# A change to a kernel

A Trainium2 kernel in Tile. Each change is traced through the code before it is run; then its result is given, and at the end why.

## The inputs

From the reference program:

~~~python
D_MODEL = 1024
BATCH = 1
SEQ = 1024
DEPTH = 1
CHUNK = 64
LEFT_CHUNKS = 8
BAND = (LEFT_CHUNKS + 1) * CHUNK
ATT_HEADS = 8
ATT_HEAD_DIM = 64
ATT_WIDTH = ATT_HEADS * ATT_HEAD_DIM
MAX_REL_DIST = 128
SGU_CHUNK = 128
SGU_GROUPS = 4
SGU_WIDTH = 512
SGU_GROUP_DIM = SGU_WIDTH // SGU_GROUPS
N_BRANCHES = 2
IN_WIDTH = 3 * ATT_WIDTH + 2 * SGU_WIDTH + N_BRANCHES * D_MODEL
D_FF = -(-(8 * D_MODEL) // (3 * 256)) * 256
EPS = 1e-6
kernel_name = "hybrid_chunk_attn_sgu_block"
_first_inputs = setup_inputs
_narrow_inputs = setup_inputs
~~~

The reference program's inputs, by name, type and shape:

~~~text
x: float32 [1, 1024, 1024]
norm_mix: float32 [1, 1024]
w_in: float32 [1, 1024, 4608]
att_rel_bias: float32 [1, 8, 257]
sgu_norm_gain: float32 [1, 512]
sgu_norm_bias: float32 [1, 512]
sgu_w: float32 [1, 4, 128, 128]
sgu_b: float32 [1, 4, 128]
w_br_att: float32 [1, 512, 1024]
w_br_sgu: float32 [1, 512, 1024]
b_gate: float32 [1, 2, 1024]
w_out: float32 [1, 1024, 1024]
norm_ffn: float32 [1, 1024]
w_ffn_in: float32 [1, 1024, 5632]
w_ffn_out: float32 [1, 2816, 1024]
norm_final: float32 [1024]
~~~

## The kernel

This version passes the check below. Parts that the changes do not touch are left out, as marked.

~~~python
from contextlib import ExitStack
from itertools import chain
import numpy as np
import concourse.bass as bass
import concourse.tile as tile
from concourse import mybir
from concourse._compat import with_exitstack
from concourse.masks import make_identity
F32 = mybir.dt.float32
F32R = mybir.dt.float32r
AF = mybir.ActivationFunctionType
OP = mybir.AluOpType
P = 128
D = 1024
S = 1024
KB = D // P
HALF = 512
NT = S // P
HEADS = 8
DH = 64
PAIRS = HEADS // 2
BANDT = 5
GROUPS = 4
DFF = 2816
# ... lines 25 to 35 stand in the diff
SUM_AT, SPREAD_AT = 12, 8
EPS = 1e-6
NEG = -1e30
GELU_A = 0.044715
GELU_C = 0.7978845608028654
@with_exitstack
def encoder_block(ctx: ExitStack, tc: tile.TileContext, xT, w_in, w_v, w_vs, w_att, w_sgu, w_out,
                  w_ffn_in, w_ffn_out, rel, sgu_wT, sgu_rows, sgu_b, vecs, out):
    nc = tc.nc
    PSUM = bass.MemoryType.PSUM
    const = ctx.enter_context(tc.tile_pool(name="const", bufs=1))
    slots = ctx.enter_context(tc.tile_pool(name="slots", bufs=36))
    wpool = ctx.enter_context(tc.tile_pool(name="wpool", bufs=2))
    tmps = ctx.enter_context(tc.tile_pool(name="tmps", bufs=4))
    small = ctx.enter_context(tc.tile_pool(name="small", bufs=4))
    dram = ctx.enter_context(tc.tile_pool(name="dram", bufs=1, space=bass.MemoryType.DRAM))
    mixer = ctx.enter_context(ExitStack())
    more = mixer.enter_context(tc.tile_pool(name="more", bufs=4))
    ps_d = ctx.enter_context(tc.tile_pool(name="ps_d", bufs=2, space=PSUM))
    banks = ctx.enter_context(ExitStack())
    ps_w = banks.enter_context(tc.tile_pool(name="ps_w", bufs=1, space=PSUM))
    ctx.enter_context(tc.manual_schedule())
    def slot(name, shape=(P, S), dt=F32, pool=slots):
        return pool.tile(list(shape), dt, name=name, tag="slot")
    def tmp(name):
        return tmps.tile([P, HALF], F32, name=name, tag="tmp")
    halves = (slice(0, HALF), slice(HALF, S))
# ... lines 63 to 68 left out
    def wide_ps(name, tag, shape=(P, S)):
        if psum["wide"] is None:
# ... lines 71 to 73 left out
    def block(name, src, cols, keep=None, lo_engine=None):
        units.append(dict(name=name, src=src, cols=cols, keep=keep, lo_engine=lo_engine))
        return units[-1]
    state = {"dma": 0, "split": 0, "current": None, "due": None}
    def two_slots(name, pool=slots):
        return [slot(f"{name}_{part}", dt=F32R, pool=pool) for part in ("hi", "lo")]
    def hi_lo_slot(name):
        t = slot(name, (P, 2, HALF), F32R)
        return t[:, 0], t[:, 1]
    def weight_parts(name, pool=wpool):
        return [pool.tile([P, D], F32R, name=f"{name}_{part}", tag=part) for part in ("hi", "lo")]
    def dma_to(n):
        while state["dma"] < min(n, len(units)):
            u = units[state["dma"]]
            u["raw"] = wpool.tile([P, u["cols"]], F32, name=u["name"] + "_raw", tag="raw")
            nc.sync.dma_start(u["raw"], u["src"])
            state["dma"] += 1
    def split_unit(step):
        u = units[state["split"]]
        dma_to(state["split"] + 1)
        u["hi"], u["lo"] = (u["keep"] or weight_parts)(u["name"])
        u["hi"], u["lo"] = u["hi"][:, :u["cols"]], u["lo"][:, :u["cols"]]
        for a in range(0, u["cols"], step):
            hi, lo, raw = (u[part][:, a:min(a + step, u["cols"])] for part in ("hi", "lo", "raw"))
            nc.scalar.copy(hi, raw)
            yield 1
            (u["lo_engine"] or nc.gpsimd).tensor_tensor(out=lo, in0=raw, in1=hi.bitcast(F32), op=OP.subtract)
            yield 1
        state["split"] += 1
        state["current"] = None
    def split_to(n):
        while state["split"] < min(n, len(units)):
            drain(state["current"] or split_unit(D))
    def split_some():
        if state["current"] is None and state["split"] < min(state["due"], len(units)):
            state["current"] = split_unit(HALF)
        if state["current"] is not None:
            next(state["current"], 0)
    def split_soon(n):
        if state["due"] is None:
# ... lines 114 to 116 left out
    def begin(u):
        n = units.index(u)
# ... lines 119 to 121 left out
    def split(dst, src, lo_engine=None):
        hi, lo = dst
        nc.scalar.copy(hi, src)
        (lo_engine or nc.gpsimd).tensor_tensor(out=lo, in0=src, in1=hi.bitcast(F32), op=OP.subtract)
    def passes(u, k, rhs):
        hi, lo = rhs
        wh, wl = u["hi"][:, k * P:(k + 1) * P], u["lo"][:, k * P:(k + 1) * P]
        return ((wh, hi), (wh, lo), (wl, hi))
    def half_unit(u, rhs, s, ps):
        kc = len(rhs)
        for k in range(kc):
            for i, (w, x) in enumerate(passes(u, k, rhs[k])):
                nc.tensor.matmul(ps, w, x[:, s], start=k == 0 and i == 0, stop=k == kc - 1 and i == 2)
                yield
    def put_low(low):
        engine, lo, src, hi = low.pop(0)
        engine.tensor_tensor(out=lo, in0=src, in1=hi, op=OP.subtract)
    def multiply(ps, weights, blocks, first):
        wh, wl = weights
        last = len(blocks) - 1
        for k, (hi, lo) in enumerate(blocks):
            ws = slice(k * P, (k + 1) * P)
            for n, (w, x) in enumerate(((wh, hi), (wh, lo), (wl, hi))):
                nc.tensor.matmul(ps, w[:, ws], x, start=first and k == 0 and n == 0, stop=k == last and n == 2,
                                 skip_group_check=True)
    pending = []
    def late_ops(keep, n=None):
        while len(pending) > keep and n != 0:
            if next(pending[0], 0) == 0:
                pending.pop(0)
            elif n is not None:
                n -= 1
    def dense(u, rhs, evac):
        begin(u)
        for half in range(2):
            ps = dense_ps(f"{u['name']}_{half}")
            s = slice(half * HALF, (half + 1) * HALF)
            late_ops(1)
            yield from half_unit(u, rhs, s, ps)
            if half:
                split_soon(units.index(u) + 3)
            ops = evac(half, s, ps)
            if ops is not None:
                pending.append(ops)
    def take(gen, n):
        for _ in range(n):
            if next(gen, 0) == 0:
                return
    def drain(*gens):
        for g in gens:
            for _ in g:
                pass
    qw, kw, uw = {}, {}, {}
    for j in range(PAIRS):
        qw[j] = block(f"wq{j}", w_in[j], D)
        kw[j] = block(f"wk{j}", w_in[4 + j], D)
        if j == 0:
            vw = [block(f"wv{i}", w_v[i], D, keep=two_slots, lo_engine=nc.vector if i >= 2 else None) for i in range(4)]
        for g in {1: (0,), 2: (1,), 3: (2, 3)}.get(j, ()):
            uw[g] = block(f"wu{g}", w_in[8 + g], D)
    gw, bw = [], {}
    for b, wb in enumerate((w_att, w_sgu)):
        for j in range(KB):
            if b == 0 and j < 2:
                gw.append(block(f"wg{j}", w_in[12 + KB * j], D))
            bw[b, j] = block(f"wb{b}_{j}", wb[j], HALF)
            if b == 0 and j == 1:
                vsw = [block(f"wvs{i}", w_vs[i], D, keep=lambda n, i=i: two_slots(n, late if i < 3 else slots)) for i in range(4)]
# ... lines 190 to 198 left out
    def inverse_rms(name, ss, n):
# ... lines 200 to 202 left out
        nc.vector.tensor_scalar(a, ss, 1.0 / D, EPS, op0=OP.mult, op1=OP.add)
        return newton(y, a, t)
    def newton(y, a, t):
# ... lines 206 to 208 left out
        nc.vector.scalar_tensor_tensor(y, t, 1.5, y, op0=OP.add, op1=OP.mult)
        return y
    def sum_features(name, acc, n, tag="v"):
        ps = wide_ps(name, tag, (P, HALF if tag == "v" else S))
        for i in range(n):
            nc.tensor.matmul(ps[:, i:i + 1], acc[:, i * P:(i + 1) * P], ones, start=True, stop=True)
# ... lines 215 to 219 left out
    acc = slot("acc")
    def load_x(k, parts=1):
        x.append(slot(f"x{k}"))
        xg.append((slot(f"xh{k}", dt=F32R), slot(f"xl{k}", dt=F32R)))
        for s in halves if parts == 2 else (slice(0, S),):
            nc.sync.dma_start(x[k][:, s], xT[k * P:(k + 1) * P, s])
            yield 1
            hi, lo = (part[:, s] for part in xg[k])
            nc.scalar.activation(hi, x[k][:, s], AF.Copy, scale=g_mix[:, k:k + 1])
            nc.vector.scalar_tensor_tensor(lo, x[k][:, s], g_mix[:, k:k + 1], hi.bitcast(F32),
                                           op0=OP.mult, op1=OP.subtract)
    def square_x(k):
        q = acc if k == 0 else slot(f"xq{k}")
# ... lines 233 to 236 left out
        if k:
            nc.vector.tensor_tensor(out=acc, in0=acc, in1=q, op=OP.add)
    def load_first(c0, c1):
        s = slice(c0 * P, c1 * P)
        for u in (qw[0], kw[0]):
            if c0 == 0:
                for part in ("raw", "hi", "lo"):
                    u[part] = wpool.tile([P, D], F32 if part == "raw" else F32R, name=u["name"] + part, tag=part)
            nc.sync.dma_start(u["raw"][:, s], u["src"][:, s])
        yield 1
        for u in (qw[0], kw[0]):
            hi, lo, raw = (u[part][:, s] for part in ("hi", "lo", "raw"))
            nc.scalar.copy(hi, raw)
            nc.gpsimd.tensor_tensor(out=lo, in0=raw, in1=hi.bitcast(F32), op=OP.subtract)
# ... lines 251 to 256 left out
    next(first_x)
    next(first_w)
    next(first_x)
    drain(first_w, first_x, load_x(1), load_first(2, 4))
    for k in range(2, KB):
        drain(load_x(k))
        square_x(k - 2)
        if k == 2:
            drain(load_first(4, KB))
            state["dma"] = state["split"] = 2
# ... lines 267 to 272 left out
    for _ in range(WAKE):
        nc.tensor.transpose(awake, ident, ident)
    first = [dense_ps("q0a"), dense_ps("q0b"), *(wide_ps(f"k0{n}", "v", (P, HALF)) for n in "ab")]
    for k in range(KB):
        of_k = [(i, half, n) for i in range(2) for n in range(3) for half in range(2)]
        for i, half, n in of_k if k else sorted(of_k, key=lambda x: x[1]):
            w, b = passes((qw, kw)[i][0], k, xg[k])[n]
            nc.tensor.matmul(first[2 * i + half], w, b[:, halves[half]], start=k == 0 and n == 0,
                             stop=k == KB - 1 and n == 2)
    def project(ps, pieces, t):
        for k in range(KB):
            u, i = pieces[k // 2], k % 2
            wh, wl = (u[part][:, i * HALF:(i + 1) * HALF] for part in ("hi", "lo"))
            hi, lo = (x[:, t * P:(t + 1) * P] for x in xg[k])
            for n, (a, b) in enumerate(((hi, wh), (hi, wl), (lo, wh))):
# ... lines 288 to 291 left out
    v = [slot(f"v{i}", (P, HEADS, 2, DH), F32R) for i in range(NT)]
    rstd = slot("rstd")
    rstd_tok = const.tile([P, NT], F32, name="rstd_tok")
    def head_operands(j):
        return {n: slot(f"{n}{j}", dt=F32R) for n in ("qa", "qb", "ka", "kb")}
    def head_evac(o, a, b, scale=None):
        def evac(half, s, ps):
            t = tmp("qkt")
            if scale is None:
# ... lines 301 to 304 left out
            nc.scalar.copy(o[a][:DH, s], t[:DH])
            yield 1
            nc.scalar.copy(o[b][DH:, s], t[DH:])
            yield 1
            nc.gpsimd.tensor_tensor(out=o[a][DH:, s], in0=t[:DH], in1=o[a][:DH, s].bitcast(F32), op=OP.subtract)
            nc.gpsimd.tensor_tensor(out=o[b][:DH, s], in0=t[DH:], in1=o[b][DH:, s].bitcast(F32), op=OP.subtract)
# ... lines 311 to 325 left out
    for t in range(NT):
# ... lines 327 to 331 left out
        elif t == 1:
# ... lines 333 to 336 left out
            for evac, tiles in ((q_evac(qk[0]), first[:2]), (k_evac(qk[0]), first[2:])):
                for half in range(2):
                    drain(evac(half, halves[half], tiles[half]))
            drain(turn_queries(0, 0))
        drain(matmuls)
# ... lines 342 to 364 left out
    def scores(i):
# ... lines 366 to 372 left out
        parts = 2 if nb == BANDT else 1
# ... lines 374 to 381 left out
        low, tot, inv = (small.tile([P, 1], F32, name=f"{n}{i}", tag=n) for n in ("low", "tot", "inv"))
# ... lines 383 to 403 left out
        hi = pairs[h][:, t % 2]
        lo = apool.tile([P, band], F32R, name=f"ptl{i}", tag="ptl")
# ... lines 406 to 409 left out
    def values(i):
        h, t = steps[i]
        e = live.pop(i)
        hi, lo = e["pt"]
# ... lines 414 to 426 left out
        first = [max(0, t + n - BANDT) for n in range(2)]
# ... lines 428 to 442 left out
    def put_values(i):
# ... lines 444 to 449 left out
        low = apool.tile([P, 2 * P], F32, name=f"low{i}", tag="low", bufs=1)[:DH]
# ... lines 451 to 472 left out
    gu = []
# ... lines 474 to 496 left out
    with tc.tile_pool(name="apool", bufs=2) as apool:
# ... lines 498 to 539 left out
        for s in halves:
            for j in range(PAIRS):
                split([x[:, s] for x in attT[j]], att[j][:, s], nc.gpsimd if j == 2 and s is halves[0] else nc.vector)
            drain(filler)
# ... lines 544 to 547 left out
    late = mixer.enter_context(tc.tile_pool(name="late", bufs=6))
    psum.update(dense=[(ps_d, "dense", 2)] * 2 + [(ps_w, "v", 2)] * 2, n=-1)
    vh = []
    rows = slot("rows", (P, 2, HALF))
# ... lines 552 to 555 left out
    def gate_values():
# ... lines 557 to 564 left out
        def gelu_end(t):
            y = vh[t // 2][:, t % 2]
            drain(rest.pop(t)(y))
# ... lines 568 to 580 left out
        for t in range(NT):
            ps = dense_ps(f"vs{t}")
            drain(project(ps, vsw, t))
# ... lines 584 to 586 left out
            drain(cubic())
# ... lines 588 to 593 left out
            if 2 < t < 5:
                after = units.index(vsw[-1]) + 1
# ... lines 596 to 607 left out
    def mix_positions(g):
        pair = sgu[g] = two_slots(f"sgu{g}")
# ... lines 610 to 612 left out
        for half in range(2):
            s = slice(half * HALF, (half + 1) * HALF)
            m = tmp("mixed")
            nc.vector.tensor_tensor(out=m.rearrange("p (n t) -> p n t", n=4), in0=mp[:, 4 * half:4 * half + 4],
                                    in1=mix[:, 1, g][:, None, :].to_broadcast([P, 4, P]), op=OP.add)
            nc.vector.scalar_tensor_tensor(m, m, 0.5, gu[g][:, s], op0=OP.mult, op1=OP.mult)
            split([d[:, s] for d in pair], m)
# ... lines 620 to 622 left out
    merged = [[None] * KB for _ in range(2)]
    def split_merged(half, js):
        for j in js:
            if merged[half][j - j % 2] is None:
                tiles = [slot(f"merged{part}{half}_{j}", (P, 2, HALF), F32R) for part in ("hi", "lo")]
                for n in range(2):
                    merged[half][j - j % 2 + n] = [t[:, n] for t in tiles]
            nc.scalar.copy(merged[half][j][0], of_branch(0, half, j))
        yield 1
        for j in js:
            hi, lo = merged[half][j]
            nc.vector.tensor_tensor(out=lo, in0=of_branch(0, half, j), in1=hi.bitcast(F32), op=OP.subtract)
    def branch_evac(b, j):
        def evac(half, s, ps):
            if j % 2 == 0:
                branch[b, half].append(slot(f"br{b}_{half}_{j}", (P, 2, HALF)))
            dst = of_branch(b, half, j)
            if j:
                nc.scalar.copy(dst, ps)
            else:
                nc.vector.tensor_tensor(out=dst, in0=ps, in1=early[b][:, s], op=OP.mult)
                if b:
                    sum_ = of_branch(0, half, 0)
                    nc.gpsimd.tensor_tensor(out=sum_, in0=sum_, in1=dst, op=OP.add)
        return evac
    right_m, xn, low_m = {}, [], []
    def at(k, half):
        return xn[k][half] if k == KB - 1 else xn[k][:, halves[half]]
    def put_m(name, k, src, tiles, n, engine=nc.vector):
        hi, lo = (t[:, n] for t in tiles)
        right_m.setdefault(name, []).append((hi, lo))
        nc.scalar.copy(hi, src)
        low_m.append((engine, lo, src, hi.bitcast(F32)))
        if len(low_m) > 1:
            put_low(low_m)
    def minus(dst, a, b):
        nc.vector.tensor_tensor(out=dst, in0=a, in1=b, op=OP.subtract)
    def gate_operands():
        raw, tiles = [], None
        for k in range(KB):
            raw.append(slot(f"xn{k}", pool=late if k < 6 else more))
            nc.sync.dma_start(raw[k], xT[k * P:(k + 1) * P, :])
        def norm(k, s):
            last = k == KB - 1
            dst = tmp("xn7")[:, :] if last and s == halves[1] else raw[k][:, s]
            nc.vector.scalar_tensor_tensor(dst, raw[k][:, s], g_mix[:, k:k + 1], rstd[:, s], op0=OP.mult, op1=OP.mult)
            return dst
        xn.append(norm(0, slice(0, S)))
        yield 1
        for k in range(KB):
            if k + 2 < KB:
                xn.append(norm(k + 1, slice(0, S)))
                yield 1
            elif k + 2 == KB:
                xn.append([norm(k + 1, s) for s in halves])
                yield 1
            name = "b11" if k < 4 else "b21"
            if k % 2 == 0:
                tiles = [slot(f"{name}{x}{k}", (P, 2, HALF), F32R) for x in "hl"]
            put_m(name, k, at(k, 0), tiles, k % 2, nc.gpsimd if k % 2 else nc.vector)
            yield 1
        for k in range(4):
            if k % 2 == 0:
                tiles = [slot(f"t1{x}{k}", (P, 2, HALF), F32R) for x in "hl"]
# ... lines 687 to 689 left out
        put_low(low_m)
# ... lines 691 to 702 left out
    def other_operands_m():
        tiles = []
        for k in range(4):
            tiles.append([slot(f"t23{x}{k}", (P, 2, HALF), F32R, pool=more if k == 0 and x == "h" else slots) for x in "hl"])
# ... lines 707 to 711 left out
        for k in range(4):
            tiles[k] = [slot(f"t4b22{x}{k}", (P, 2, HALF), F32R, pool=more if k == 3 else late) for x in "hl"]
# ... lines 714 to 717 left out
        put_low(low_m)
    for half, s in enumerate(halves):
        gate_of_first(0, s)
    ending = iter(())
    for j in range(KB):
        if j == 1:
            for n, _ in enumerate(dense(gw[1], xg, early_gate(1))):
                if n % 12 == 11:
                    split_to(units.index(vsw[n // 12]) + 1)
        for n, _ in enumerate(dense(bw[0, j], attT, branch_evac(0, j))):
            if n % 4 == 3:
                next(ending, 0)
        if j == 1:
            ending = gate_values()
            next(ending)
# ... lines 733 to 739 left out
    order_m = [(p[0], int(p[1])) for p in "11 12 21 61 51 71 22 41 31 62 13 52 72 23 42 32 63 53 73 33 43".split()]
    order_m += [(p, j) for j in range(4, KB) for p in "1625734"]
    moving = {"1": "b11", "2": "b21", "3": "b22", "4": "t4", "5": "t1", "6": "t2", "7": "t3"}
    bank_of = {"1": ("c1", True), "2": ("c1", False), "5": ("c3", True), "3": ("c3", False),
               "6": ("c2", True), "7": ("c2", False), "4": ("c2", False)}
    raws_m, parts_m, state_m = {}, {}, {"next": 0}
    live_m = {j: {} for j in range(1, KB)}
    def load_gate(b, j, half=None):
        if j < KB:
            src = w_in[12 + KB * b + j]
            if b:
                raws_m[b, j, half] = places[:, half]
                nc.sync.dma_start(raws_m[b, j, half], src[:, halves[half]])
            else:
                t = wpool.tile([P, D], F32, name=f"wg{b}_{j}", tag="raw")
                nc.sync.dma_start(t, src)
                raws_m[b, j, 0], raws_m[b, j, 1] = (t[:, s] for s in halves)
    def prepare_m(n):
        while state_m["next"] < min(n, len(order_m)):
            i = state_m["next"]
            p, j = order_m[i]
            if i % 2 == 0:
                parts_m[i // 2] = weight_parts(f"wm{i}")
            a11, a12, a21, a22 = (raws_m.get((b, j, half)) for b in range(2) for half in range(2))
# ... lines 764 to 766 left out
            if p == "6":
                live_m[j]["s3"] = combine(late.tile([P, HALF], F32, name=f"s3_{j}", tag="s3", bufs=1), OP.subtract, a11, a21)
                combine(a21, OP.add, a21, a22)
                src = combine(a11, OP.subtract, a21, a11)
            elif p == "3":
                src = combine(a12, OP.subtract, a12, a11)
            else:
                src = {"1": a11, "2": a12, "4": a22, "5": a21, "7": live_m.get(j, {}).get("s3")}[p]
            c = slice(i % 2 * HALF, (i % 2 + 1) * HALF)
            split([x[:, c] for x in parts_m[i // 2]], src, nc.vector if p in "67" else None)
            if p == "3":
                load_gate(0, j + 2)
            elif p in "54":
                load_gate(1, j + 1, int(p == "4"))
            state_m["next"] += 1
    def product_m(i):
        p, j = order_m[i]
        e = live_m[j]
        name, first = (f"p{p}", True) if p in "12" else bank_of[p]
        if first:
            e[name] = dense_ps(f"m{name}_{j}")
        multiply(e[name], [x[:, i % 2 * HALF:(i % 2 + 1) * HALF] for x in parts_m[i // 2]], right_m[moving[p]], first)
    def collect_m(i):
# ... lines 790 to 796 left out
        def whole():
            js = {2: (0, 1), 3: (2, 3), 5: (4, 5), 6: (6,), 7: (7,)}.get(j, ())
            if js:
                yield 1
                yield from split_merged(0, js)
                yield 1
                yield from split_merged(1, js)
        if p == "1":
            e["s"] = of_branch(1, j - 1, 0) if j < 3 else late.tile([P, HALF], F32, name=f"p1_{j}", tag="p1", bufs=1)
            nc.scalar.copy(e["s"], e["p1"])
        elif p == "2":
            x = tmp(f"ga{j}")
            op(vector, x, e["p2"], e["s"], OP.add)
# ... lines 810 to 813 left out
        elif p == "6":
            e["g"] = tmp(f"gb{j}")
            op(vector, e["g"], e["c2"], e["s"], OP.add)
        elif p == "5":
            e["m"] = tmp(f"gd{j}")
            op(vector, e["m"], e["c3"], e["s"], OP.add)
        elif p == "7":
            x = e["m"]
            op(vector, x, e["c2"], x, OP.add)
# ... lines 823 to 826 left out
        elif p == "3":
            x = e["g"]
            op(vector, x, e["c3"], x, OP.add)
# ... lines 830 to 833 left out
            yield 1
            op(vector, of_branch(0, 1, j), x, e["m"], OP.add)
        elif p == "4":
            x = tmp(f"gc{j}")
            op(vector, x, e["c2"], e["s"], OP.add)
            yield 1
            gate(1, x, x)
            yield 1
            op(vector, x, x, of_branch(1, 0, j), OP.mult)
            op(vector, of_branch(0, 0, j), x, of_branch(0, 0, j), OP.add)
            yield from whole()
    for j in range(KB):
        for n, _ in enumerate(dense(bw[1, j], sgu, branch_evac(1, j))):
            if n % 6 == 5:
                next(ending, 0)
        if j == KB - 2:
            places = slot("places", (P, 2, HALF), pool=more)
            load_gate(0, 1)
            load_gate(0, 2)
            load_gate(1, 1, 0)
            load_gate(1, 1, 1)
# ... lines 855 to 868 stand in the diff
        prepare_m(i + 3 + (i == 0))
        if (p, j) == ("2", KB - 1):
            load_w(0)
            load_w(1)
        if (p, j) == ("3", KB - 1):
            split_w(0)
        if (p, j) == ("4", KB - 1):
            load_w(2)
            split_w(1)
        product_m(i)
        for g in pending[:]:
            if next(g, 0) == 0:
                pending.remove(g)
        g = collect_m(i)
        if next(g, 0):
            pending.append(g)
        take(ending, (4, 3, 3, 3, 2, 2)[i] if i < 6 else 0)
    while pending:
        for g in pending[:]:
            if next(g, 0) == 0:
                pending.remove(g)
    mixer.close()
    ffn = ctx.enter_context(ExitStack())
    fpool = ffn.enter_context(tc.tile_pool(name="fpool", bufs=2))
    def ftmp(name):
        return fpool.tile([P, HALF], F32, name=name, tag="ftmp", bufs=6)
    h = []
    h_dram = dram.tile([KB, P, S], F32, name="h_dram")
    act_dram = dram.tile([FB, P, S], F32, name="act_dram")
    def add_squares(acc, x, first, engine):
        if first:
            nc.scalar.activation(acc, x, AF.Square)
            return
        q = tmp("sq")[:, :x.shape[1]]
        nc.scalar.activation(q, x, AF.Square)
        engine.tensor_tensor(out=acc, in0=acc, in1=q, op=OP.add)
    def residual(j):
        if j < KB:
            h.append(slot(f"h{j}"))
            nc.sync.dma_start(h[j], xT[j * P:(j + 1) * P, :])
    def operand(name):
        return [[slot(f"{name}{part}{i}", (P, 2, HALF), F32R) for i in range(2)] for part in "hl"]
    def put(name, k, src, lo_engine):
        split([x[k // 2][:, k % 2] for x in right[name]], src, lo_engine)
    right = {}
# ... lines 914 to 920 stand in the diff
        if f + 1 < AHEAD:
            order += [("5", f + 1), ("4", f)]
        elif f + 1 < FB:
            order += [("1", f + 1), ("4", f), ("2", f + 1)]
        else:
            order += [("4", f)]
# ... lines 927 to 934 stand in the diff
        if f < FB:
            load_raw(f, 0)
            load_raw(f, 1)
    def combine(name, op, x, y):
        t = fpool.tile([P, HALF], F32, name=name, tag="sum", bufs=3)
        nc.vector.tensor_tensor(out=t, in0=x, in1=y, op=op)
        return t
    def prepare_to(n):
        while state_f["next"] < min(n, len(order)):
            i = state_f["next"]
# ... lines 945 to 951 stand in the diff
                src = sums["s2"] = combine(f"s2_{f}", OP.subtract, sums["s1"], g0)
            elif p == "3":
                src = combine(f"s4_{f}", OP.subtract, g1, sums["s2"])
            elif p == "7":
# ... lines 956 to 975 stand in the diff
        x = h[j][:, halves[half]]
        if first:
            nc.scalar.activation(acc[half], x, AF.Square)
        else:
            q = tmp("sq")
# ... lines 981 to 987 stand in the diff
            nc.sync.dma_start(h_dram[j], h[j])
    def do_lazy(n):
        for _ in range(min(n, len(lazy))):
            lazy.pop(0)()
    banks_w = {}
    def product_w(j, half, ks=range(KB)):
        if ks[0] == 0:
            banks_w[j, half] = dense_ps(f"wo{j}_{half}")
        for k in ks:
            for n, (w, x) in enumerate(passes(parts_w[j], k, merged[half][k])):
                nc.tensor.matmul(banks_w[j, half], w, x, start=k == 0 and n == 0, stop=k == KB - 1 and n == 2,
                                 skip_group_check=True)
# ... lines 1000 to 1039 stand in the diff
            bc = dense_ps("bc2_0")
# ... lines 1041 to 1050 stand in the diff
        e = live.setdefault(f, {})
        name, first = bank_of[p]
        if first:
            e[name] = dense_ps(f"{name}_{f}")
        multiply(e[name], [x[:, i % 2 * HALF:(i % 2 + 1) * HALF] for x in parts[i // 2]],
                 [[x[k // 2][:, k % 2] for x in right[moving[p]]] for k in range(4)], first)
        if i % 2:
            del parts[i // 2]
    def store_act(f, half, x):
        nc.sync.dma_start(act_dram[f][:, halves[half]], x)
    def collect(i):
        p, f = order[i]
        e = live[f]
        if p == "1":
            if f < 2:
                e["sg"] = [ftmp(f"p1_{f}"), ftmp(f"g0_{f}")]
            else:
                t = slot(f"sg{f}", (P, 2, HALF))
                e["sg"] = [t[:, 0], t[:, 1]]
            nc.scalar.copy(e["sg"][0], e["c1"])
        elif p == "2":
            nc.scalar.activation(e["sg"][1], e["c1"], AF.Silu)
        elif p == "5":
            e["p15"] = ftmp(f"p15_{f}")
            nc.vector.tensor_tensor(out=e["p15"], in0=e["c3"], in1=e["sg"][0], op=OP.add)
        elif p == "6":
            e["g"] = tmp(f"g{f}")
            nc.vector.tensor_tensor(out=e["g"], in0=e["c2"], in1=e["sg"][0], op=OP.add)
        elif p == "3":
            nc.vector.tensor_tensor(out=e["g"], in0=e["c3"], in1=e["g"], op=OP.add)
            nc.scalar.activation(e["g"], e["g"], AF.Silu)
        elif p == "7":
            u = tmp(f"u1_{f}")
            nc.vector.tensor_tensor(out=u, in0=e["c2"], in1=e["p15"], op=OP.add)
            nc.vector.tensor_tensor(out=u, in0=u, in1=e["g"], op=OP.mult)
            store_act(f, 1, u)
        else:
            u = tmp(f"u0_{f}")
            nc.vector.tensor_tensor(out=u, in0=e["c2"], in1=e["sg"][0], op=OP.add)
            nc.vector.tensor_tensor(out=u, in0=u, in1=e["sg"][1], op=OP.mult)
            store_act(f, 0, u)
            del live[f]
    b12, t12, b22 = [], [], []
    def at(tiles, k):
        return tiles[k // 2][:, k % 2]
    def fill(tiles, name):
        tiles.extend(slot(f"{name}{i}", (P, 2, HALF)) for i in range(2))
    def other_operands(bc):
        low = []
# ... lines 1100 to 1106 stand in the diff
        fill(t12, "t12")
        right["t1"] = operand("t1")
        for k in range(4):
            normed(k, halves[1], bc, at(b12, k))
            nc.vector.tensor_tensor(out=at(t12, k), in0=at(b12, k), in1=at(exact, k), op=OP.subtract)
            put_later("t1", k, at(t12, k))
            yield 1
        fill(b22, "b22f")
        right["t2"] = operand("t2")
        for k in range(4):
            normed(4 + k, halves[1], bc, at(b22, k))
            nc.vector.tensor_tensor(out=at(t12, k), in0=at(b22, k), in1=at(t12, k), op=OP.subtract)
            put_later("t2", k, at(t12, k))
            yield 1
        right["b22"] = operand("b22")
        for k in range(4):
            put_later("b22", k, at(b22, k))
            yield 1
        for name, tiles, x, y in (("t3", b12, b22, b12), ("t4", exact[2:], exact[2:], t12)):
            right[name] = operand(name)
            for k in range(4):
                nc.vector.tensor_tensor(out=at(tiles, k), in0=at(x, k), in1=at(y, k), op=OP.subtract)
                put_later(name, k, at(tiles, k))
                yield 1
        put_low(low)
    order_g = [(0, r, p) for p, r in (("1", 0), ("1", 1), ("1", 2), ("2", 0), ("1", 3), ("2", 1), ("2", 2), ("2", 3))]
    order_g += [(c, r, p) for c in range(PARTS) for r in range(4) for p in ("1652734" if c else "65734")]
# ... lines 1134 to 1173 stand in the diff
    for i in range(last_pair - 5):
        prepare_to(i + 4)
# ... lines 1176 to 1191 stand in the diff
    staged, right_g, act = {}, {}, {}
    def stage_act(f):
        staged[f] = slot(f"stage{f}")
        nc.sync.dma_start(staged[f], act_dram[f])
    def operands_g(c):
        low = []
        one, two = ([staged.pop(6 * c + 3 * i + k) for k in range(3)] for i in range(2))
        x = {n: [t[:, halves[h]] for t in ts] for n, ts, h in
             (("b11", one, 0), ("b12", one, 1), ("b21", two, 0), ("b22", two, 1))}
        x.update(t1=x["b11"], t2=x["b11"], t3=x["b12"], t4=x["b21"])
        sums = dict(t1=("b12", "b11"), t2=("b22", "t1"), t3=("b22", "b12"), t4=("b21", "t2"))
        n = 0
        for name in ("b11", "t1", "t2", "b21", "t3", "b22", "t4") if c else ("b11", "b21", "t1", "t2", "t3", "b22", "t4"):
            right_g[c, name] = []
            for k in range(3):
                src = x[name][k]
                if name in sums:
                    y, z = (x[m][k] for m in sums[name])
                    nc.vector.tensor_tensor(out=src, in0=y, in1=z, op=OP.subtract)
                hi, lo = hi_lo_slot(f"{name}_{c}_{k}")
                right_g[c, name].append((hi, lo))
                nc.scalar.copy(hi, src)
                low.append((nc.vector if LOW_G[min(c, 1)][n] else nc.gpsimd, lo, src, hi.bitcast(F32)))
                n += 1
                if len(low) > 1:
                    put_low(low)
                yield 1
        put_low(low)
    parts_g, state_g = {}, {"next": 0}
    def prepare_g(n):
        while state_g["next"] < min(n, len(order_g)):
            i = state_g["next"]
            t = wpool.tile([P, D], F32R, name=f"g{i}", tag=("raw", "raw", "hi", "lo", "hi", "lo")[i % 6])
            nc.sync.dma_start(t[:, :2 * W3].bitcast(F32), g_dram[i])
            parts_g[i] = t[:, :W3], t[:, W3:2 * W3]
            state_g["next"] += 1
    banks_g = {}
    def product_g(i):
        c, r, p = order_g[i]
        name, first = bank_of[p]
        if first:
            banks_g[name, r] = dense_ps(f"{name}_{c}_{r}")
        multiply(banks_g[name, r], parts_g.pop(i), right_g[c, moving[p]], first)
    def collect_g(i):
        c, r, p = order_g[i]
        if p == "1" and c == 0:
            nc.scalar.copy(first_g[:, r], banks_g["c1", r])
            return
        name, row, half = {"1": ("c1", None, None), "2": ("c1", 0, 0), "5": ("c3", 1, 1), "3": ("c3", 0, 1),
                           "6": ("c2", 0, 1), "7": ("c2", 1, 1), "4": ("c2", 1, 0)}[p]
        dst = first_g[:, r] if p == "1" else h[2 * r + row][:, halves[half]]
        nc.vector.tensor_tensor(out=dst, in0=dst, in1=banks_g[name, r], op=OP.add)
        if p == "4" and c == PARTS - 1:
            for row, half in ((0, 1), (1, 1), (1, 0)):
                dst = h[2 * r + row][:, halves[half]]
                nc.gpsimd.tensor_tensor(out=dst, in0=dst, in1=first_g[:, r], op=OP.add)
    def split_act(f):
        act[f] = two_slots(f"act{f}")
        split(act[f], staged.pop(f), nc.vector)
    coming = iter(())
    for i in range(last_pair - 5, len(order)):
# ... lines 1253 to 1255 left out
        if order[i] == ("5", FB - 1):
            coming = operands_g(0)
        prepare_to(i + 5)
        product(i)
        prepare_g({("5", FB - 1): 4, ("3", FB - 1): 6}.get(order[i], 2 if i > last_pair else 0))
        collect(i)
        take(coming, 2 if order[i] in (("5", FB - 1), ("6", FB - 1), ("3", FB - 1)) else 1)
        if order[i] == ("7", FB - 1):
# ... lines 1264 to 1268 left out
    first_g = gpool.tile([P, 4, HALF], F32, name="first_g", tag="first")
    for j in range(0, KB, 2):
        nc.sync.dma_start(h_all[:, j:j + 2], h_dram[j:j + 2].rearrange("k p t -> p k t"))
    later = [i for i in range(8) if order_g[i][2] == "2"]
    for i, (c, r, p) in enumerate(order_g):
# ... lines 1274 to 1282 left out
        if 0 <= f < 6 and 6 * (c + 1) + f < FB:
# ... lines 1284 to 1287 left out
        elif n in (12, 15, 18, 21):
            split_act(6 * PARTS + (n - 12) // 3)
        take(coming, TAKE_G[i] if i < len(TAKE_G) else 1)
        if i == len(order_g) - 4:
            split_to(units.index(fo[0]) + 1)
    act = [act[f] for f in range(6 * PARTS, FB)]
    acc = slot("acc3")
# ... lines 1295 to 1297 left out
    def finish(i):
        a, b = token_parts[i]
        s = slice(a, b)
        n = (b - a) // P
        ps = wide_ps(f"ss3_{i}", "v")
        for t in range(n):
            ts = slice(t * P, (t + 1) * P)
            nc.tensor.matmul(ps[:, t:t + 1], acc[:, s][:, ts], ones, start=True, stop=False)
# ... lines 1306 to 1311 left out
        nc.scalar.copy(rstd, ps)
        yield 1
        for j in range(KB):
# ... lines 1315 to 1317 left out
            if j in (0, 2, 5, 7):
                j0 = {0: 0, 2: 1, 5: 3, 7: 6}[j]
                rows = out[j0 * P:(j + 1) * P, s]
                nc.sync.dma_start(rows.rearrange("(k p) t -> p k t", p=P), h_all[:, j0:j + 1, s])
            yield 1
    end = iter(())
    for i, (a, b) in enumerate(token_parts):
        s = slice(a, b)
        for j in range(KB):
            ps = dense_ps(f"last{i}_{j}")[:, :b - a]
            drain(half_unit(fo[j], act, s, ps))
            if i == 0 and j + 1 < KB:
                begin(fo[j + 1])
            nc.vector.tensor_tensor(out=h[j][:, s], in0=h[j][:, s], in1=ps, op=OP.add)
            if 1 < j:
                nc.vector.tensor_tensor(out=acc[:, s], in0=acc[:, s], in1=squares[i], op=OP.add)
            squares[i] = tmp(f"sq3_{i}_{j}")[:, :b - a] if j else acc[:, s]
            nc.scalar.activation(squares[i], h[j][:, s], AF.Square)
            nc.scalar.activation(h[j][:, s], h[j][:, s], AF.Copy, scale=g_fin[:, j:j + 1])
            if i:
                take(end, {2: 1, 4: 2, 5: 2, 6: 1}.get(j, 0))
        drain(end)
        end = finish(i)
    drain(end)
# ... lines 1342 to 1346 left out
def kernel(**inputs):
    import concourse.bacc as _bacc
    from concourse.bass_utils import run_bass_kernel_spmd as _run
# ... lines 1350 to 1352 left out
    arrays = {
# ... lines 1354 to 1360 left out
        "w_ffn_in": _blocks(a["w_ffn_in"][0]),
# ... lines 1362 to 1373 left out
    out = nc.dram_tensor("out", (D, S), F32, kind="ExternalOutput").ap()
# ... lines 1375 to 1378 left out
~~~

## The check

Each version is built for the chip and then run in the instruction-level simulator with its race detector on. The run must end, and the outputs must be finite and agree with the reference within bounds. A version can fail by a data race, a semaphore race, a deadlock, NaN or inf, wrong values, a read of memory that it has not written, or a refusal by the build. The simulator fills memory that was never written with NaN and refuses most reads of bytes that still belong to an earlier tile. Tile gives a tile its slot at its first write; tiles of one tag take their slots in the order in which the code first writes them, while other ready work may be reordered; a deadlock over slots is found when the kernel is built.

## Change 1, to the kernel above

~~~diff
--- before.py
+++ after.py
@@ -25,11 +25,11 @@
 FB = DFF // P
 PARTS = 3
 LAST = FB - 6 * PARTS
-TAKE_F = (0, 2, 1, 2, 0, 2, 3, 2, 2, 4, 2, 1)
+TAKE_F = (0, 0, 1, 1, 1, 1, 1, 1, 1, 1)
 TAKE_G = (0, 2, 1, 1, 1, 3, 2, 2, 2, 2, 2, 1, 1, 1, 1, 1, 1, 2, 1, 1, 2, 0, 3)
-POOL_LO = (0, 2, 6)
 VECTOR_LO = "1247"
-MAKE_FROM = 18
+MAKE_FROM = 32
+MADE, AHEAD = 4, 6
 LOW_G = ((0, 1, 1, 1, 0, 1, 0, 1, 1, 1, 0, 1, 0, 1, 1, 1, 0, 1, 0, 1, 1), (1, 0, 0, 0, 0, 1, 1, 0, 1, 0, 0, 1, 0, 0, 1, 0, 1, 1, 0, 0, 1))
 SHARES = (((4, 5), (4, 4)), ((4, 3), (4, 4)), ((4, 3), (6, 4)), ((4, 4), (3, 3)))
 WAKE = 18
@@ -855,14 +855,13 @@
             prepare_m(2)
     raws_w, parts_w = {}, {}
     def load_w(j):
-        pool = wpool if j in (0, 2) else fpool if j in (4, 6) else None
-        raws_w[j] = slot(f"wo{j}") if pool is None else pool.tile([P, D], F32, name=f"wo{j}", tag="raw")
+        raws_w[j] = slot(f"wo{j}") if j == 1 else wpool.tile([P, D], F32, name=f"wo{j}", tag="raw")
         nc.sync.dma_start(raws_w[j], w_out[j])
     def split_w(j):
-        hi, lo = two_slots(f"wo_{j}") if j == 0 else weight_parts(f"wo_{j}", fpool if j in (3, 4, 7) else wpool)
+        hi, lo = two_slots(f"wo_{j}") if j in (0, 3, 4, 5) else weight_parts(f"wo_{j}", fpool if j > 5 else wpool)
         parts_w[j] = dict(hi=hi, lo=lo)
-        for n, s in enumerate(halves):
-            split((hi[:, s], lo[:, s]), raws_w[j][:, s], nc.vector if n else None)
+        for s in halves:
+            split((hi[:, s], lo[:, s]), raws_w[j][:, s], nc.vector)
     drain(ending)
     ending = other_operands_m()
     for i, (p, j) in enumerate(order_m):
@@ -914,7 +913,6 @@
     exact = [slot(f"exact{i}", (P, 2, HALF)) for i in range(KB // 2)]
     def normed(k, s, bc, dst):
         nc.vector.scalar_tensor_tensor(dst, h[k][:, s], g_ffn[:, k:k + 1], bc, op0=OP.mult, op1=OP.mult)
-    AHEAD = 4
     order = [("1", 0)] + [x for f in range(1, AHEAD) for x in (("1", f), ("2", f - 1))] + [("2", AHEAD - 1)]
     for f in range(FB):
         order += [("5", f)] * (f == 0 or f >= AHEAD) + [("6", f), ("3", f), ("7", f)]
@@ -927,8 +925,7 @@
     raws, sums, parts, state_f, low_f = {}, {}, {}, {"next": 0}, []
     def load_raw(f, i):
         name = f"f{'gu'[i]}{f}"
-        pool = (fpool, wpool)[i if f < 2 else 1 - f % 2]
-        t = slot(name) if 2 <= f < AHEAD else pool.tile([P, D], F32, name=name, tag="raw")
+        t = (wpool, fpool)[f % 2].tile([P, D], F32, name=name, tag="raw")
         nc.sync.dma_start(t, w_ffn_in[i * FB + f])
         raws.setdefault(f, []).append(t)
     def load_pair(f):
@@ -945,7 +942,14 @@
             p, f = order[i]
             if i % 2 == 0:
                 parts[i // 2] = weight_parts(f"w{i}", (fpool, fpool, wpool, wpool)[i // 2 % 4])
-            (g0, g1), (u0, u1) = ((x[:, :HALF], x[:, HALF:]) for x in (raws[f][0], raws[f][-1]))
+            c = slice(i % 2 * HALF, (i % 2 + 1) * HALF)
+            hi, lo = (x[:, c] for x in parts[i // 2])
+            state_f["next"] += 1
+            if f < MADE:
+                for n, part in enumerate((hi, lo)):
+                    nc.sync.dma_start(part.bitcast(F32), f_dram[f, int(p) - 1][:, halves[n]])
+                continue
+            (g0, g1), (u0, u1) = ((x[:, :HALF], x[:, HALF:]) for x in raws[f])
             if p == "5":
                 src = sums["s1"] = combine(f"s1_{f}", OP.add, u0, u1)
             elif p == "6":
@@ -956,20 +960,15 @@
                 src = combine(f"s3_{f}", OP.subtract, g0, u0)
             else:
                 src = {"1": g0, "2": g1, "4": u1}[p]
-            c = slice(i % 2 * HALF, (i % 2 + 1) * HALF)
-            hi, lo = (x[:, c] for x in parts[i // 2])
             nc.scalar.copy(hi, src)
             while low_f:
                 put_low(low_f)
-            if f >= AHEAD and p in VECTOR_LO and i < len(order) - 1:
+            if p in VECTOR_LO and i < len(order) - 1:
                 low_f.append((nc.vector, lo, src, hi.bitcast(F32)))
             else:
                 nc.gpsimd.tensor_tensor(out=lo, in0=src, in1=hi.bitcast(F32), op=OP.subtract)
-            if (p, f) == ("7", 1):
-                load_pair(5)
-            if p == "4" and (f == 1 or f > 3):
-                load_pair(4 if f == 1 else f + 2)
-            state_f["next"] += 1
+            if p == "4":
+                load_pair(f + 2)
     acc = [ftmp("acc0"), ftmp("acc1")]
     lazy = []
     def finish_row(j, half, first=False, last=False):
@@ -981,7 +980,7 @@
             nc.scalar.activation(q, x, AF.Square)
             if last:
                 do_lazy(99)
-            lazy.append(lambda: (nc.vector if last else nc.gpsimd).tensor_tensor(out=acc[half], in0=acc[half], in1=q, op=OP.add))
+            lazy.append(lambda: nc.vector.tensor_tensor(out=acc[half], in0=acc[half], in1=q, op=OP.add))
             if last:
                 do_lazy(99)
         if half:
@@ -1000,40 +999,70 @@
     def collect_w(j, half):
         dst = h[j][:, halves[half]]
         nc.vector.tensor_tensor(out=dst, in0=dst, in1=banks_w.pop((j, half)), op=OP.add)
-        finish_row(j, half, first=j == 0, last=(j, half) in ((KB - 1, 0), (KB - 2, 1)))
-    load_w(4)
-    load_w(6)
+        finish_row(j, half, first=(j, half) in (order_w[0], order_w[KB]), last=(j, half) in ((KB - 1, 0), order_w[-1]))
     for j in range(KB):
         residual(j)
-        if j == 1:
-            load_w(3)
+    load_w(3)
+    def products_of(name, rows, width, put):
+        late_lo = []
+        def finish_lo():
+            for p, t, src in late_lo:
+                nc.vector.tensor_tensor(out=t[:, width:2 * width], in0=src, in1=t[:, :width].bitcast(F32), op=OP.subtract)
+                put(p, t[:, :2 * width].bitcast(F32))
+            late_lo.clear()
+        yield 1
+        yield 1
+        (a11, a12), (a21, a22) = ((t[:, :width], t[:, width:2 * width]) for t in rows)
+        kept = slot(f"{name}s", (P, 2, HALF))
+        s1, s3 = (kept[:, n, :width] for n in range(2))
+        for p in "1725634":
+            if p == "7":
+                nc.vector.tensor_tensor(out=s3, in0=a11, in1=a21, op=OP.subtract)
+            elif p == "5":
+                nc.vector.tensor_tensor(out=s1, in0=a21, in1=a22, op=OP.add)
+            elif p == "6":
+                nc.vector.tensor_tensor(out=a11, in0=s1, in1=a11, op=OP.subtract)
+            elif p == "3":
+                nc.vector.tensor_tensor(out=a12, in0=a12, in1=a11, op=OP.subtract)
+            src = {"1": a11, "2": a12, "4": a22, "5": s1, "6": a11, "7": s3, "3": a12}[p]
+            t = slot(f"{name}_{p}", dt=F32R)
+            nc.scalar.copy(t[:, :width], src)
+            finish_lo()
+            late_lo.append((p, t, src))
+            yield 1
+        finish_lo()
+        yield 1
+    f_dram = dram.tile([MADE, 7, P, D], F32, name="f_dram")
+    def weights_f():
+        for f in range(MADE):
+            rows = []
+            for i in range(2):
+                t = fpool.tile([P, D], F32, name=f"m{'gu'[i]}{f}", tag="raw")
+                nc.sync.dma_start(t, w_ffn_in[i * FB + f])
+                rows.append(t)
+            yield from products_of(f"fw{f}", rows, HALF,
+                                   lambda p, t: nc.sync.dma_start(f_dram[f, int(p) - 1], t))
     def first_operands(k):
         if k % 4 == 0:
             right[("b11", "b21")[k // 4]] = operand(("b11", "b21")[k // 4])
         blk = exact[k // 2][:, k % 2]
         normed(k, halves[0], bc, blk)
-        put(("b11", "b21")[k // 4], k % 4, blk, nc.gpsimd if k in POOL_LO else nc.vector)
-    order_w = [(0, 0), (1, 0), (0, 1), (1, 1), (2, 0), (2, 1), (3, 0), (3, 1), (4, 0), (5, 0), (6, 0), (7, 0),
-               (4, 1), (7, 1), (5, 1), (6, 1)]
-    ready_w = {0: 2, 3: 3, 5: 4, 6: 5, 7: 6, 8: 7}
+        put(("b11", "b21")[k // 4], k % 4, blk, nc.vector)
+    order_w = [(j, 0) for j in range(KB)] + [(j, 1) for j in (6, 7, 0, 3, 4, 5, 1, 2)]
+    making = weights_f()
     for i, (j, half) in enumerate(order_w):
-        n = i - 12
-        if i in ready_w:
-            split_w(ready_w[i])
-        if i == 1:
-            load_w(5)
-            load_w(7)
+        n = i - KB
+        if i < 6:
+            split_w(i + 2)
+            if i < 4:
+                load_w(i + 4)
         if i == 0:
             for m in range(2):
                 product_w(m, 0, range(KB - 1))
         product_w(j, half, (KB - 1,) if i < 2 else range(KB))
         if i == 9:
-            for f in range(AHEAD):
-                load_raw(f, 0)
             nc.scalar.activation(warm, ones, AF.Silu)
-        if i == 10:
-            load_raw(0, 1)
-            load_raw(1, 1)
+            load_pair(4)
         if n == 0:
             cols = inverse_rms("rms2_0", sum_features("ss2_0", acc[0], 4), 4)
         if n == 1:
@@ -1041,10 +1070,13 @@
             spread(cols, bc, 4)
         collect_w(j, half)
         do_lazy(1)
-        for k in ((), (0, 1), (2, 3, 4), (5, 6, 7))[n] if n >= 0 else ():
+        for k in ((), (0,), (1, 2), (3,), (4, 5), (6,), (7,), ())[n] if n >= 0 else ():
             first_operands(k)
-        if n >= 1:
-            prepare_to((2, 3, 4)[n - 1])
+        take(making, 3)
+        if n == 5:
+            prepare_to(4)
+    drain(making)
+    load_pair(5)
     live = {}
     def product(i):
         p, f = order[i]
@@ -1100,7 +1132,7 @@
         def put_later(name, k, src):
             hi, lo = (x[k // 2][:, k % 2] for x in right[name])
             nc.scalar.copy(hi, src)
-            low.append((nc.vector if k % 2 else nc.gpsimd, lo, src, hi.bitcast(F32)))
+            low.append((nc.vector, lo, src, hi.bitcast(F32)))
             if len(low) > 1:
                 put_low(low)
         fill(b12, "b12")
@@ -1134,40 +1166,13 @@
     W3 = 3 * P
     g_dram = dram.tile([len(order_g), P, 2 * W3], F32, name="g_dram")
     def weights_g():
-        late_lo = []
-        def finish_lo():
-            for n, t, src in late_lo:
-                nc.vector.tensor_tensor(out=t[:, W3:2 * W3], in0=src, in1=t[:, :W3].bitcast(F32), op=OP.subtract)
-                nc.sync.dma_start(g_dram[n], t[:, :2 * W3].bitcast(F32))
-            late_lo.clear()
         for c in range(PARTS):
             for r in range(4):
                 rows = [slot(f"fo{c}_{j}") for j in (2 * r, 2 * r + 1)]
                 for t, j in zip(rows, (2 * r, 2 * r + 1)):
                     nc.sync.dma_start(t[:, :2 * W3], w_ffn_out[j][:, c * 2 * W3:(c + 1) * 2 * W3])
-                yield 1
-                yield 1
-                (a11, a12), (a21, a22) = ((t[:, :W3], t[:, W3:2 * W3]) for t in rows)
-                kept = slot(f"gs{c}_{r}", (P, 2, HALF))
-                s1, s3 = (kept[:, n, :W3] for n in range(2))
-                for p in "1725634":
-                    if p == "7":
-                        nc.vector.tensor_tensor(out=s3, in0=a11, in1=a21, op=OP.subtract)
-                    elif p == "5":
-                        nc.vector.tensor_tensor(out=s1, in0=a21, in1=a22, op=OP.add)
-                    elif p == "6":
-                        nc.vector.tensor_tensor(out=a11, in0=s1, in1=a11, op=OP.subtract)
-                    elif p == "3":
-                        nc.vector.tensor_tensor(out=a12, in0=a12, in1=a11, op=OP.subtract)
-                    src = {"1": a11, "2": a12, "4": a22, "5": s1, "6": a11, "7": s3, "3": a12}[p]
-                    n = order_g.index((c, r, p))
-                    t = slot(f"g{n}", dt=F32R)
-                    nc.scalar.copy(t[:, :W3], src)
-                    finish_lo()
-                    late_lo.append((n, t, src))
-                    yield 1
-                finish_lo()
-                yield 1
+                yield from products_of(f"gw{c}_{r}", rows, W3,
+                                       lambda p, t: nc.sync.dma_start(g_dram[order_g.index((c, r, p))], t))
     others = iter(())
     making = weights_g()
     last_pair = order.index(("4", FB - 2))
@@ -1176,16 +1181,14 @@
         product(i)
         collect(i)
         if i == 0:
-            load_raw(2, 1)
-            load_raw(3, 1)
             cols = inverse_rms("rms2_1", sum_features("ss2_1", acc[1], 4), 4)
-        if i == 1:
+        if i == 2:
             bc = dense_ps("bc2_1")
             spread(cols, bc, 4)
             others = other_operands(bc)
         take(others, TAKE_F[i] if i < len(TAKE_F) else 2)
         if i >= MAKE_FROM:
-            take(making, 1)
+            take(making, 1 + (i % 8 == 0))
     drain(making)
     fo = [block(f"fo{j}", w_ffn_out[j][:, PARTS * 6 * P:], LAST * P, keep=hi_lo_slot,
                 lo_engine=nc.vector if j == 1 else None) for j in range(KB)]
~~~

### Trace

1. The hunks, in order.
- Constants: `TAKE_F` and `MAKE_FROM` change, `MADE, AHEAD = 4, 6` arrive, `POOL_LO` goes.
- `load_w`/`split_w`: raw blocks use `wpool` except j=1; parts 0, 3, 4, 5 use slots, 6 and 7 `fpool`, the rest `wpool`; both lo halves move to the vector engine.
- `order` is built with AHEAD 6.
- `load_raw`: pool by `f % 2`, tag "raw".
- `prepare_to`: for `f < MADE`, parts come by DMA from `f_dram`, then `continue`; the low-part deferral now covers every unmade f.
- `finish_row`: the lazy sum moves to the vector engine.
- `order_w`, `products_of`, `weights_f` and `f_dram` are new; `first_operands` is spread over more turns.
- `put_later` lows move to the vector engine.
- `weights_g` calls `products_of`.
- The main loop spreads `bc2_1` at i=2 and takes `making` at a different pace.

2. Are the `wpool` raw buffers free in time? Tag "raw" has 2. `load_w(3)` follows wo0, whose reader `split_w(0)` is already written. At i=0 `split_w(2)` precedes `load_w(4)`; at i=1 `split_w(3)` precedes `load_w(5)`; i=3 splits 5 and loads 7; i=5 splits 7. Each load follows the last reader of the buffer it takes, so this closes.

3. Do the slots fit in the output phase? `merged` takes 2 x 4 x 2 = 16, h takes 8, wo_0 2, and wo_3, wo_4, wo_5 6: 32 by i=3. `products_of` needs `kept` and two t tiles, because the low of one product is written after the copy of the next: 35 of 36 at the peak. After i=7, 8 merged slots go, before `exact` and `operand` start at i=9. At i=12 there are 8 merged, 8 h, 2 for wo_5, 9 operand tiles and 3 in the making. No shortage follows from these printed users.

4. Do the first and last flags still fit? `order_w[0]` is (0,0) and `order_w[8]` is (6,1), so each `acc` half starts with a plain square. The last ones are (7,0) at i=7 and (2,1) at i=15, where `do_lazy(99)` empties the list. The sum for half 0 is at i=8, after i=7. The store of `h_dram[j]` comes at half 1, when half 0 is complete.

5. Is `f_dram` written before it is read? One f has 2 + 7 + 1 = 10 yields, four have 40. Three are taken per turn, so up to 42 calls are made by i=13, where `prepare_to(4)` stands after `take(making, 3)`. Every p of "1725634" is stored at `int(p) - 1`, hi in the first 512 columns and lo in the second; the reader takes `halves[n]` in the same order. The bytes agree.

6. Does the second norm broadcast hold its bank too long? `bc` comes at i=2, and its eight norms end with the take at i=9; allocations at i=3, 5, 7 and 9 come meanwhile. The number of banks at that point is in lines left out. Even there, `collect(9)` is a scalar copy, so the last norm on the vector engine does not stand behind product 9. The printed lines show no cycle here. `bc2_0` from i=9 to i=14 depends on the same unseen count, so it is not used for the verdict.

7. The order with AHEAD 6, by hand: 0 ("1",0), 1 ("1",1), 2 ("2",0), 3 ("1",2), 4 ("2",1), 5 ("1",3), 6 ("2",2), 7 ("1",4), 8 ("2",3), 9 ("1",5), 10 ("2",4), 11 ("2",5), 12 ("5",0), 13 to 15 ("6",0), ("3",0), ("7",0), 16 ("5",1), 17 ("4",0), 18 ("6",1). Then five per f: 21 ("5",2), 26 ("5",3), 31 ("5",4).

8. Is every deferred low emitted before its product? `low_f.append((nc.vector, lo, ...))` puts it off, and only `while low_f: put_low(low_f)` emits it. The made branch reaches `continue` before that loop. Index 7 is deferred, 8 skips the flush, 9 flushes; `prepare_to(i + 4)` at i=7 reaches index 10, so product 7 is safe. Index 9 is flushed at 10, and 10 at 11. Index 11 is ("2",5), with "2" in `VECTOR_LO`, so it is deferred. Indices 12 to 30 are all f 0 to 3: each one continues. The flush comes only at index 31, prepared in turn i=28.

9. Product 11 is written in turn i=11. It reads `parts[5]`, columns 512 to 1024 of hi and lo. Those columns of lo have no earlier writer: index 10 fills only columns 0 to 512. The matmul with `wl` is thus written 17 turns before the subtract that makes its operand, a read of unwritten or foreign bytes if the run gets there.

10. What does the late subtract do to the buffer? Parts follow `(fpool, fpool, wpool, wpool)[i // 2 % 4]`, so `fpool` tags hi and lo serve parts 0, 1, 4, 5, 8, 9 with two buffers. Part 9 (indices 18, 19) needs a lo buffer of this tag. The release of part 5's lo depends on all its accessors, the subtract of turn 28 among them. Part 9 is first written at index 18, prepared in turn 14.

11. Can that subtract run earlier? Product 18 needs part 9. `collect(18)`, p "6", is a vector `tensor_tensor` on its bank, and it precedes the subtract in the vector stream. The kernel enters `tc.manual_schedule()`, so the written order is taken for each engine's stream; the Trainium skill's PSUM page says the VectorE queue is strict FIFO. If part 9 has to take the lo buffer of part 5, the ring is: subtract after collect 18, after product 18, after part 9's write, after part 5's release, after the subtract. No other line flushes `low_f`.

12. `put_later` and `weights_g` keep their own flushes: `finish_lo()` ends each group and `put_low(low)` ends `other_operands`. Neither touches `low_f`.

13. The fault is the stranded low of ("2",5). It reads an unwritten half and also holds the part 5 buffer until turn 28. A slot ring is met while the kernel is built, before any simulated read, so a deadlock is the forecast. If no ring forms, the unwritten read at product 11 would come first instead.

Verdict before the run: it deadlocks (chance of passing: 4 in 100).

### Result

The version read memory that it had not written, or went out of bounds.

~~~text
RuntimeError: Attempt to read data for sbuf tensor w10_lo_6525 (id: 1001) accessed memory that's potentially conflicting with
  - w2_lo_6379 (line 84, id: 975)
~~~

## Trying a fix

Steps 8 and 9 found this. w10_lo is the lo tile of parts[5]; product 11 reads its columns 512 to 1024 before the deferred subtract of ("2", 5) writes them. Those bytes still belong to w2_lo, the fpool lo tile of parts[1]. The made branch needs the flush.

~~~diff
--- before.py
+++ after.py
@@ -947,4 +947,6 @@
             state_f["next"] += 1
             if f < MADE:
+                while low_f:
+                    put_low(low_f)
                 for n, part in enumerate((hi, lo)):
                     nc.sync.dma_start(part.bitcast(F32), f_dram[f, int(p) - 1][:, halves[n]])
~~~

Index 12 is prepared in turn 9, so the subtract of index 11 is now written before product 11; index 7 is flushed at 8. The flush adds no tile. By the printed users the slots stay within the 36 while t3 is made. The first message could hide a value error or race in the f_dram path, but its columns and product numbers agree, so a pass is likely. Chance of passing: 85 in 100.

The patched version passed the check.

The run confirms that, with the flush in the made branch, the read is gone and no second fault stops the check. It does not prove a chip result, since the patched version was not run on a chip. The patch cures the fault: product 11 now follows its operand's subtract. It gives up only the longer deferral of index 7 and index 11; no other printed place needs the same mend.

## Why change 1 failed

The check refuses most reads of bytes that still belong to an earlier tile; claiming one half of a tile does not fill the other. Before the change every prepared index reached `while low_f`, so a deferred subtract waited for one index at most.

A chip would be harmed: the code makes the matmul use the old low part left by `("1",2)`. How large the error would be is not run.

The trace in hindsight. Steps 8 and 9 found the cause exactly. The error lies in steps 11 and 13, which ranked a slot ring above it. Step 11 says "the written order is taken for each engine's stream", resting on `tc.manual_schedule()` and on the strict VectorE queue. A FIFO queue keeps the order in which instructions are issued to it; it does not say where the builder places them.

The check's text says that other ready work may be reordered, but `tc.manual_schedule()` keeps the written order on each engine here. By its data the late subtract needs only `src`, `hi` and the end of product 11's read. But the ring also needs part 9 to take the lo buffer of part 5, and of the two buffers part 8's is free after product 17. How the build placed part 9 is not shown; only that the run reached a refused read. The unwritten read needs no such assumption, since the matmul comes first in the code in either case.

Step 10 also miscounts: `prepare_to(i + 4)` reaches index i + 3, so index 18 is prepared in turn 15, not 14. In the patched version the subtract is written before index 18, so the ring is absent. Step 1 has two slips that do not bear on the result: `order_w` is not new but reordered, and only the first lo half of `split_w` moves to the vector engine, since the second was already there.

To carry over. When a new branch leaves a loop body by `continue`, list what the skipped lines still owed to earlier iterations, such as a deferred write, and find the first read of it. Rank a read written before its only write above a slot deadlock that needs one particular buffer of a tag while another buffer of that tag can come free.
